# A change to a kernel

A Trainium2 kernel in raw Bass. Each change is traced through the code before it is run; then its result is given, and at the end why.

## The inputs

From the reference program:

~~~python
D_MODEL = 1024
BATCH = 1
SEQ = 1024
DEPTH = 1
CHUNK = 64
SSM_GROUP = 16
D_SSM = D_MODEL // 4
SSM_GROUPS = D_SSM // SSM_GROUP
SSM_STATE = 64
DT_MIN = 0.001
DT_MAX = 0.1
D_POOL = D_MODEL // 2
POOL_WINDOWS = (2, 4, 8, 16)
POOL_GROUPS = len(POOL_WINDOWS)
POOL_GC = D_POOL // POOL_GROUPS
POOL_MAX = max(POOL_WINDOWS)
D_IN = D_SSM + D_POOL + 2 * D_MODEL
N_EXPERT_GROUPS = 4
EXPERTS_PER_GROUP = 8
N_EXPERTS = N_EXPERT_GROUPS * EXPERTS_PER_GROUP
TOP_K_FINE = 2
D_EXPERT = D_MODEL // 2
N_MOD = 6
EPS = 1e-6
kernel_name = "hybrid_s5_pool_hiermoe_block"
~~~

The reference program's inputs, by name, type and shape:

~~~text
x: float32 [1, 1024, 1024]
c: float32 [1, 1024]
w_mod: float32 [1, 1024, 6144]
b_mod: float32 [1, 6144]
norm1_g: float32 [1, 1024]
w_in: float32 [1, 1024, 2816]
b_in: float32 [1, 2816]
ssm_lam_re: float32 [1, 16, 64]
ssm_lam_im: float32 [1, 16, 64]
ssm_log_dt: float32 [1, 16]
ssm_b_re: float32 [1, 16, 64, 16]
ssm_b_im: float32 [1, 16, 64, 16]
ssm_c_re: float32 [1, 16, 16, 64]
ssm_c_im: float32 [1, 16, 16, 64]
ssm_d: float32 [1, 256]
ssm_w_glu: float32 [1, 256, 256]
ssm_b_glu: float32 [1, 256]
pool_w: float32 [1, 4, 128, 128]
pool_scale: float32 [1, 512]
w_proj_ssm: float32 [1, 256, 1024]
w_proj_pool: float32 [1, 512, 1024]
w_out: float32 [1, 1024, 1024]
norm2_g: float32 [1, 1024]
router_coarse_w: float32 [1, 1024, 4]
router_coarse_b: float32 [1, 4]
router_fine_w: float32 [1, 1024, 32]
router_fine_b: float32 [1, 32]
moe_w_gate: float32 [1, 32, 1024, 512]
moe_w_up: float32 [1, 32, 1024, 512]
moe_w_down: float32 [1, 32, 512, 1024]
norm_f_g: float32 [1024]
~~~

## The kernel

This version passes the check below. Parts that the changes do not touch are left out, as marked.

~~~python
from contextlib import ExitStack
import numpy as np
import concourse.bass as bass
from concourse import mybir
ALU = mybir.AluOpType
ACT = mybir.ActivationFunctionType
AX = mybir.AxisListType
F32 = mybir.dt.float32
I32 = mybir.dt.int32
ds = bass.ds
P = 128
D = 1024
SEQ = 1024
J = SEQ // P
KD = D // P
HALF = 512
D_SSM, D_POOL = 256, 512
G, CH, ST = 16, 16, 64
WINDOWS = (2, 4, 8, 16)
NG, EPG = 4, 8
NE = NG * EPG
# ... lines 22 to 28 stand in the diff
V_BMOD, V_N1, V_N2, V_BIN, V_PSC, V_BGLU, V_C, V_ROWS = 0, 48, 56, 64, 86, 90, 92, 100
A_UT = 0
A_WRING = 8192
A_BT = 11264
# ... lines 33 to 41 left out
A_WOUT = A_POOL
A_ROUTE = A_WOUT + 8192
ARENA = A_SIN + 2048
def program(nc, a):
    ctx = ExitStack()
    sems = {}
    def sem(name):
        if name not in sems:
            sems[name] = ctx.enter_context(nc.semaphore(name))
        return sems[name]
    def sb(name, shape, dt=F32):
        return ctx.enter_context(nc.sbuf_tensor(name, shape, dt))
# ... lines 54 to 70 stand in the diff
        ypos = sb("ypos", [P, 2 * J], I32)
        def ar(off, n):
            return arena[:, off:off + n]
        h = H[:, :].rearrange("p (j d) -> p j d", j=J)
        uT = ar(A_UT, 8192).rearrange("p (k t) -> p k t", k=KD)
        wring = [ar(A_WRING + 1536 * s, 1536) for s in range(2)]
        wgate = [w[:, 0:1024].rearrange("p (k n) -> p k n", k=KD) for w in wring]
        wproj = [w[:, 1024:1536].rearrange("p (k n) -> p k n", k=4) for w in wring]
        bT = ar(A_BT, 4096).rearrange("p (g t) -> p g t", g=4)
        merged = ar(A_MERGED, 8192).rearrange("p (k t) -> p k t", k=KD)
        wsp = ar(A_WSP, 6144).rearrange("p (k n) -> p k n", k=KD)
        pool_buf = [ar(A_POOL + 1032 * i, 1032).rearrange("p (j c) -> p j c", j=J) for i in range(3)]
        cos_t = ar(A_COS, 2048).rearrange("p (g c) -> p g c", g=G)
        Xs = ar(A_COS, 2064).rearrange("p (g c) -> p g c", g=G)
        Tm = ar(A_T, 2048).rearrange("p (g n) -> p g n", g=G)
        CA = ar(A_CA, 2304).rearrange("p (g t h) -> p g t h", g=G, t=9)
        BPT = ar(A_BPT, 2048).rearrange("p (g n) -> p g n", g=G)
        yT = ar(A_BPT, 2048).rearrange("p (k t) -> p k t", k=2)
        sin_t = ar(A_SIN, 2048).rearrange("p (g c) -> p g c", g=G)
        zT = ar(A_SIN, 2048).rearrange("p (k t) -> p k t", k=2)
        modw = [ar(A_BT, 2048), ar(A_BT + 2048, 2048), ar(A_TMP, 2048)]
        modw = [m.rearrange("p (k n) -> p k n", k=KD) for m in modw]
        wout = ar(A_WOUT, 8192).rearrange("p (k n) -> p k n", k=KD)
        BP = ar(A_UT, 2048).rearrange("p (g n) -> p g n", g=G)
        ptmp = ar(A_UT + 2048, 2304)
        K0 = arena[0:CH, A_UT + 4352:A_UT + 8192].rearrange("p (g n) -> p g n", g=G)
        B_st, B_sw, C_st, C_sw = (work[:, 256 * i:256 * i + 256].rearrange("p (g h) -> p g h", g=G) for i in range(4))
        C_rows = work[:, 1024:1536].rearrange("p (s b n) -> p s b n", s=2, b=2)
        lam_rows = work[0:G, 1536:1792].rearrange("p (s n) -> p s n", s=2)
        pw_re = work[:, 1792:1936].rearrange("p (g t) -> p g t", g=G)
        pw_im = work[:, 1936:2080].rearrange("p (g t) -> p g t", g=G)
        Bb_st = work[:, 2080:2336].rearrange("p (g h) -> p g h", g=G)
        Bb_sw = work[:, 2336:2592].rearrange("p (g h) -> p g h", g=G)
        t16 = work[:, 2592:3456].rearrange("p (v g) -> p v g", g=G)
        vrows = ar(A_POOL, P)
        tab_tmp = ar(A_POOL + P, 1024).rearrange("p (g c) -> p g c", g=G)
# ... lines 107 to 111 left out
        SB = H[:, 6144:8192].rearrange("p (g c) -> p g c", g=G)
        Ysp = H[:, 4096:6144].rearrange("p (j g h) -> p j g h", j=J, g=G)
        gate1_bc, S2_bc, A2_bc = (work[:, 1024 * i:1024 * i + 1024] for i in range(3))
        slotw = [ar(12288 * s, 12288) for s in range(RING)]
# ... lines 116 to 133 stand in the diff
        ssq, rstd = small[:, 32:40], small[:, 40:48]
        half_neg = small[:, 48:49]
        phase_r8 = route[:, 0:16]
# ... lines 137 to 154 stand in the diff
        later = table(P)
        L = per_tile(NG + NE)
        rsc = table(8 * J).rearrange("p (v j) -> p v j", j=J)
        falling = table(EPG)
        g_hot, cdiff, cexp = per_tile(NG), per_tile(NG), per_tile(NG)
        fsel4 = per_tile(NE).rearrange("p j (i g) -> p j i g", g=NG)
        fsel, fdiff = per_tile(EPG), table(J)
        hot = [per_tile(EPG), per_tile(EPG)]
        wpick = table(2 * J).rearrange("p (k j) -> p k j", k=2)
        pick = [per_tile(NE), per_tile(NE)]
        M_all, M_before = table(J * NE), table(J * NE)
# ... lines 166 to 173 stand in the diff
        oh_hi = table(2 * J * MAX_TILES).rearrange("p (i s) -> p i s", s=MAX_TILES)
        wsave = small[:, 56:72].rearrange("p (k j) -> p k j", k=2)
        x_v = a["x"].rearrange("b (c j) d -> (b c) j d", j=J)
        out_v = a["out"].rearrange("b (c j) d -> (b c) j d", j=J)
        u2_v = u2_rows.rearrange("(c j) d -> c j d", j=J)
# ... lines 179 to 186 left out
        GP0 = D_SSM + D_POOL + D
# ... lines 188 to 190 left out
        def bcast(ap, n):
            return ap.rearrange("(o n) -> o n", o=1).to_broadcast([P, n]) if len(ap.shape) == 1 else ap.to_broadcast([P, n])
        wglu = sb("wglu", [P, 2 * D_SSM])[:, :].rearrange("p (k n) -> p k n", k=2)
        wpool = sb("wpool", [P, 4 * P])[:, :].rearrange("p (k n) -> p k n", k=4)
        NMOD1 = 2 * D // MODC
        NMOD = 6 * D // MODC
        FREE_NE = NE - RING
        def stand(eng, name):
            eng.sem_inc(sem("stood_" + name), 1)
        block = ctx.enter_context(nc.Block())
        @block.sync
        def _(sp):
            def load(dst, src, name):
                sp.dma_start(dst, src).then_inc(sem(name), 16)
            at = 0
            for name in ("b_mod", "norm1_g", "norm2_g", "b_in", "pool_scale", "ssm_b_glu", "c"):
                src = rows128(a[name])
                load(vrows[at:at + src.shape[0], :], src, "vrows_in")
                at += src.shape[0]
            for s, name in enumerate(("ssm_lam_re", "ssm_lam_im")):
                for half in range(2):
                    load(lam_rows[:, s, ST * half:ST * half + ST],
                         a[name].rearrange("l g p -> (l g) p"), "ssm_in")
            load(t16[:, 0, :], bcast(a["ssm_log_dt"], G), "ssm_in")
# ... lines 215 to 220 left out
            for q in range(4):
                load(h[:, 2 * q:2 * q + 2, :], x_v[:, 2 * q:2 * q + 2, :], f"x_in{q}")
            for i in range(NMOD1):
                if i >= RING:
                    sp.wait_ge(sem("modw_used"), i - RING + 1)
                load(modw[i % RING], wmod_v[:, :, MODC * i:MODC * i + MODC], f"modw_in{i % RING}")
            load(wsp[:, :, 0:D_SSM], win_v[:, :, 0:D_SSM], "wsp_in")
            load(wsp[:, :, D_SSM:768], win_v[:, :, D_SSM:768], "wsp_pool_in")
            load(d_bc, bcast(a["ssm_d"], D_SSM), "bias_in")
            load(bu_bc, bcast(a["b_in"][:, 0:D_SSM], D_SSM), "bias_in")
            for i in range(NMOD1, NMOD):
                sp.wait_ge(sem("modw_used"), i - RING + 1)
                load(modw[i % RING], wmod_v[:, :, MODC * i:MODC * i + MODC], f"modw_in{i % RING}")
            load(wglu, a["ssm_w_glu"].rearrange("l (k p) n -> p (l k) n", p=P), "wglu_in")
            load(wpool, a["pool_w"].rearrange("l g c d -> c (l g) d"), "wpool_in")
            load(rbias[:, 0:NG], bcast(a["router_coarse_b"], NG), "rbias_in")
            load(rbias[:, NG:NG + NE], bcast(a["router_fine_b"], NE), "rbias_in")
            def gate_weights(item, step2, s, wait):
                proj_v, nk, first = (wps_v, 2, GS0) if step2 else (wpp_v, 4, GP0)
                if wait is not None:
                    sp.wait_ge(sem("gate_mm"), wait)
                sp.dma_start(wgate[s], win_v[:, :, ds(item * 128 + (first - step2 * D), P)]).then_inc(sem(f"wring_in{s}"), 16)
                sp.dma_start(wproj[s][:, 0:nk, :], proj_v[:, :, ds(item * 128 - step2 * D, P)]).then_inc(sem(f"wproj_in{s}"), 16)
            for s in range(2):
                gate_weights(s, 0, s, None)
            with sp.Fori(1, KD // 2) as n:
                for s in range(2):
                    gate_weights(n * 2 + s, 0, s, n * 4 + (2 * s - 2))
            with sp.Fori(KD // 2, KD) as n:
                for s in range(2):
                    gate_weights(n * 2 + s, 1, s, n * 4 + (2 * s - 2))
            sp.wait_ge(sem("z_done"), 4)
            load(wout, wout_v, "wout_in")
            load(h, x_v, "x_again")
            load(u2t[0], bcast(a["norm2_g"], D), "n2_in")
            sp.wait_ge(sem("gate_mm"), 4 * KD)
            load(rw[:, :, 0:NG], a["router_coarse_w"].rearrange("l (k p) n -> p (l k) n", p=P), "rw_in")
            load(rw[:, :, NG:NG + NE], a["router_fine_w"].rearrange("l (k p) n -> p (l k) n", p=P), "rw_in")
            def load_expert(e, s):
                sp.dma_start(e_gate[s], eg_v[ds(e, 1)].rearrange("e p k n -> p (e k) n")).then_inc(sem(f"gateup_in{s}"), 16)
                sp.dma_start(e_up[s], eu_v[ds(e, 1)].rearrange("e p k n -> p (e k) n")).then_inc(sem(f"gateup_in{s}"), 16)
# ... lines 262 to 269 stand in the diff
            for s in range(2):
                sp.wait_ge(sem(f"u2_out{s}"), 16 * (J // 2))
            load_expert(2, 2)
            def next_expert(e, s):
                last = sp.value_load(tstart_i[0:1, ds(e - (RING - 1), 1)], min_val=1, max_val=MAX_TILES)
                sp.wait_ge(sem("tiles_done"), last)
                load_expert(e, s)
            with sp.Fori(1, NE // RING) as n:
                for s in range(RING):
# ... lines 279 to 284 stand in the diff
            def step(ins):
                own[0] += 1
                ins.then_inc(sem("pool_step"), 1)
                pool.wait_ge(sem("pool_step"), own[0])
            gp = nc.gpsimd
            gp.memset(ident[:, :], 0.0)
            gp.memset(ones[:, :], 1.0)
            gp.memset(half_neg, -0.5)
            gp.memset(nsgn, 1.0)
            step(gp.memset(sgn, -1.0))
            step(gp.memset(nsgn[ST:P, :], -1.0))
            step(gp.memset(sgn[ST:P, :], 1.0))
# ... lines 297 to 304 stand in the diff
                        allow_small_or_imprecise_dtypes=True)
            step(gp.memset(slot_tok[:, :], 0))
            for w in range(4):
                last = gp.tensor_scalar(pool_rcp[:, w], pool_rcp[:, w], float(WINDOWS[w]), None, ALU.min)
            last.then_inc(sem("consts_done"), 1)
            pool.wait_ge(sem("ms1_done"), 1)
            gp.tensor_tensor(rstd, rstd, half_neg.to_broadcast([P, J]), ALU.pow).then_inc(sem("rstd1_done"), 1)
            pool.wait_ge(sem("in_evac"), 12)
# ... lines 313 to 324 stand in the diff
                gp.tensor_tensor(rstd[:, j:j + 1], rstd[:, j:j + 1], half_neg, ALU.pow).then_inc(sem("rstd2_done"), 1)
            pool.wait_ge(sem("wout_done"), J)
            step(gp.memset(later, 1.0))
            gp.affine_select(out=later, in_=later, compare_op=ALU.is_gt, fill=0.0,
                             base=0, pattern=[[1, P]], channel_multiplier=-1).then_inc(sem("later_done"), 1)
            pool.wait_ge(sem("routed"), 1)
            for s in range(2):
                pool.wait_ge(sem(f"u2_out{s}"), 16 * (J // 2))
            gp.memset(idx_now[:, :], 0).then_inc(sem("x_rows_used"), 1)
# ... lines 334 to 344 stand in the diff
                    if t >= 2:
                        pool.wait_ge(sem("combined"), t - 1)
                    for k in range(2):
                        n = (2 * t + k) % 4
                        gp.indirect_dma_start(ycomb[n], None, y_rows, bass.IndirectOffsetOnAxis(
                            ap=ypos[:, J * k + t:J * k + t + 1], axis=0)).then_inc(sem(f"ycomb_in{n}"), 16)
                if t:
                    j = t - 1
                    pool.wait_ge(sem("ssq3_done"), j + 1)
                    step(gp.tensor_scalar(rstd[:, j:j + 1], ssq[:, j:j + 1], 1.0 / D, EPS, ALU.mult, ALU.add))
                    gp.tensor_tensor(rstd[:, j:j + 1], rstd[:, j:j + 1], half_neg, ALU.pow).then_inc(sem("rstd3_done"), 1)
        @block.tensor
        def _(pe):
            mm, tp = nc.tensor.matmul, nc.tensor.transpose
            def group(out, pairs):
                for i, (lhsT, rhs) in enumerate(pairs):
                    last = mm(out, lhsT, rhs, start=(i == 0), stop=(i == len(pairs) - 1))
                return last
            pe.wait_ge(sem("ident_done"), 1)
            pe.wait_ge(sem("vrows_in"), 16 * 7)
            tp(ps[:, 0, 0:V_ROWS], vrows[0:V_ROWS, :], ident[0:V_ROWS, 0:V_ROWS]).then_inc(sem("vec_mm"), 1)
            pe.wait_ge(sem("ssm_in"), 16 * 13)
            for s in range(2):
                tp(ps[:, 2, G * s:G * s + G], lam_rows[:, s, :], ident[0:G, 0:G])
            for s in range(2):
                for b in range(2):
                    last = tp(ps[:, 1, 256 * s + 128 * b:256 * s + 128 * b + 128], C_rows[:, s, b, :], ident[:, :])
            last.then_inc(sem("param_mm"), 1)
            def mod_columns(first, last_chunk, bank):
                for i in range(first, last_chunk):
                    pe.wait_ge(sem(f"modw_in{i % RING}"), 16 * (i // RING + 1))
                    for b in range(2):
                        last = group(ps[:, bank, 2 * i + b:2 * i + b + 1],
                                     [(modw[i % RING][:, k, 128 * b:128 * b + 128], csil[:, k:k + 1]) for k in range(KD)])
# ... lines 379 to 382 left out
            for g in range(G):
                last = mm(ps[0:CH, 2 + g // 4, 128 * (g % 4):128 * (g % 4) + 128], Bb_st[:, g, :], CA[:, g, 0:8, :],
# ... lines 385 to 406 left out
            def pool_project(gi):
# ... lines 408 to 410 left out
                for half in range(2):
                    group(ps[:, 4 + 2 * (gi % 2) + half, :],
                          [(wsp[:, k, col:col + 128], uT[:, k, HALF * half:HALF * half + HALF]) for k in range(KD)]).then_inc(sem("px_mm"), 1)
# ... lines 414 to 446 left out
            def gate_pair(n, step2):
                rhs, nk = (zT, 2) if step2 else (bT, 4)
                for s in range(2):
                    pe.wait_ge(sem(f"wring_in{s}"), n * 16 + 16 * (1 + 4 * step2))
                    pe.wait_ge(sem(f"wproj_in{s}"), n * 16 + 16 * (1 + 4 * step2))
                    for half in range(2):
# ... lines 453 to 456 left out
                        group(ps[:, 5 + 2 * half, :], [(wproj[s][:, k, :], rhs[:, k, cols]) for k in range(nk)]).then_inc(sem("proj_mm"), 1)
                        group(ps[:, 4 + 2 * half, :], [(wgate[s][:, k, :], uT[:, k, cols]) for k in range(KD)]).then_inc(sem("gate_mm"), 1)
# ... lines 459 to 470 left out
            for cb in range(2):
                for half in range(2):
                    for j in range(4):
                        last = tp(ps[:, 2 * cb + half, 128 * j:128 * j + 128],
                                  Ysp[:, 4 * half + j, 8 * cb:8 * cb + 8].rearrange("p g h -> p (g h)"), ident[:, :])
# ... lines 476 to 478 left out
            for ob in range(2):
                for half in range(2):
                    group(ps[:, 2 * ob + half, :], [(wglu[:, k, 128 * ob:128 * ob + 128], yT[:, k, HALF * half:HALF * half + HALF])
                                                   for k in range(2)]).then_inc(sem("glu_mm"), 1)
            pe.wait_ge(sem("z_done"), 4)
            with pe.Fori(0, KD // 2) as n:
                gate_pair(n, 1)
            pe.wait_ge(sem("mul_done"), 4 * KD + 2)
            for q in range(6):
                last = mm(ps[:, q, :], ones[:, :], work[:, HALF * q:HALF * q + HALF], start=True, stop=True)
# ... lines 489 to 492 left out
            for t in range(J + 2):
                if t < J:
                    if t >= 2:
                        pe.wait_ge(sem("h_psum_read"), 2 * (t - 1))
                    for half in range(2):
                        last = group(ps[:, 2 * (t % 2) + half, :],
                                     [(merged[:, k, 128 * t:128 * t + 128], wout[:, k, HALF * half:HALF * half + HALF]) for k in range(KD)])
                    last.then_inc(sem("wout_done"), 1)
                if 1 <= t <= J:
# ... lines 502 to 504 left out
                    for k in range(KD):
                        last = tp(ps[:, 4 + k // 4, 128 * (k % 4):128 * (k % 4) + 128], u2t[(t - 1) % 2][:, 128 * k:128 * k + 128], ident[:, :])
                    last.then_inc(sem("u2t_mm"), 1)
                if t >= 2:
                    j = t - 2
                    pe.wait_ge(sem("u2t_evac"), 2 * (j + 1))
                    group(ps[:, 6, (NG + NE) * j:(NG + NE) * (j + 1)],
                          [(u2T[j % 2][:, k, :], rw[:, k, :]) for k in range(KD)]).then_inc(sem("router_mm"), 1)
            pe.wait_ge(sem("picks_done"), 1)
# ... lines 514 to 570 stand in the diff
            act.wait_ge(sem("vec_done"), 1)
            fn(csil, vec[:, V_C:V_C + 8], ACT.Sigmoid).then_inc(sem("csig_done"), 1)
            for j in range(J):
# ... lines 574 to 576 left out
                fn(sg[:, :], h[:, j, :], ACT.Square, accum_out=ssq[:, j:j + 1]).then_inc(sem("ssq1_done"), 1)
            act.wait_ge(sem("k0_mm"), 1)
            act.wait_ge(sem("k0_zero"), 1)
            for q in range(4):
                fn(K0[:, 4 * q:4 * q + 4, 112:240], ps[0:CH, 2 + q, :].rearrange("p (g n) -> p g n", g=4), ACT.Copy).then_inc(sem("k0_evac"), 1)
# ... lines 582 to 585 left out
            for q in range(4):
                fn(BPT[:, 4 * q:4 * q + 4, :], ps[:, 2 + q, :].rearrange("p (g n) -> p g n", g=4), ACT.Copy).then_inc(sem("bpt_evac"), 1)
            act.wait_ge(sem("mod1_done"), 1)
            act.wait_ge(sem("t_in"), 16 * J)
            for half in range(2):
                for k in range(0, KD, 2):
                    n = KD * half + k
                    act.wait_ge(sem("ut_mm"), n + 1)
                    fn(uT[:, k, HALF * half:HALF * half + HALF], ps[:, n % 4, :], ACT.Identity,
                       scale=A1[:, k:k + 1], bias=S1[:, k:k + 1]).then_inc(sem("ut_act"), 1)
            def pool_in(gi):
# ... lines 597 to 600 left out
                for half in range(2):
                    act.wait_ge(sem("px_mm"), 2 * gi + half + 1)
                    fn(pool_buf[0][:, 4 * half:4 * half + 4, 1:P + 1],
                       ps[:, 4 + 2 * (gi % 2) + half, :].rearrange("p (j c) -> p j c", j=4), ACT.Identity,
                       bias=vec[:, V_BIN + 2 + 3 - gi:V_BIN + 3 + 3 - gi]).then_inc(sem("gate_bank_free"), 1)
            def pool_out(gi):
# ... lines 607 to 609 left out
                for half in range(2):
                    fn(bT[:, 3 - gi, HALF * half:HALF * half + HALF], ps[:, 2 * (gi % 2) + half, :], ACT.Copy,
                       scale=vec[:, V_PSC + 3 - gi:V_PSC + 4 - gi]).then_inc(sem("bt_evac"), 1)
            pool_in(0)
            for q in range(4):
                act.wait_ge(sem("v_mm"), q + 1)
                fn(V[:, 4 * q:4 * q + 4, :], ps[:, q, :].rearrange("p (g n) -> p g n", g=4), ACT.Copy).then_inc(sem("v_evac"), 1)
            pool_in(1)
            for q in range(4):
# ... lines 619 to 621 left out
                fn(SA[:, dst, :], src, ACT.Copy).then_inc(sem("in_evac"), 1)
                fn(SB[0:ST, dst, :], src[ST:P], ACT.Copy).then_inc(sem("in_evac"), 1)
                fn(SB[ST:P, dst, :], src[0:ST], ACT.Copy).then_inc(sem("in_evac"), 1)
# ... lines 625 to 629 left out
            def gate_pair(n, step2):
                for s in range(2):
                    for half in range(2):
                        it = n * 4 + (2 * s + half + 16 * step2)
                        act.wait_ge(sem("gate_mm"), it + 1)
                        act.wait_ge(sem("mul_done"), it + 1)
                        stand(act, "act")
# ... lines 637 to 645 stand in the diff
            act.wait_ge(sem("y_evac"), 1)
            fn(gtmp, Y_flat, ACT.Square).then_inc(sem("ysq_done"), 1)
            act.wait_ge(sem("gelu_arg"), 1)
            fn(gtmp, gtmp, ACT.Sigmoid, scale=2.0 * (2.0 / np.pi) ** 0.5).then_inc(sem("gelu_sig"), 1)
            gate_pair(3, 0)
            for cb in range(2):
                for half in range(2):
                    act.wait_ge(sem("yt_mm"), 2 * cb + half + 1)
                    fn(yT[:, cb, HALF * half:HALF * half + HALF], ps[:, 2 * cb + half, :], ACT.Copy).then_inc(sem("yt_evac"), 1)
            for ob in range(2):
                for half in range(2):
# ... lines 657 to 660 left out
                    fn(sg[:, HALF * half:HALF * half + HALF], ps[:, 2 * ob + half, :], ACT.Sigmoid,
                       bias=vec[:, V_BGLU + ob:V_BGLU + ob + 1]).then_inc(sem("glu_sig"), 1)
            act.wait_ge(sem("z_done"), 4)
            with act.Fori(0, KD // 2) as n:
                gate_pair(n, 1)
            def second_norm(j):
# ... lines 667 to 669 left out
                fn(sg[:, :], h[:, j, :], ACT.Square, accum_out=ssq[:, j:j + 1]).then_inc(sem("ssq2_done"), 1)
            def rows_out(j):
# ... lines 672 to 676 left out
                for b in range(2):
                    fn(u2T[j % 2][:, 4 * b:4 * b + 4, :], ps[:, 4 + b, :].rearrange("p (k t) -> p k t", k=4), ACT.Copy).then_inc(sem("u2t_evac"), 1)
# ... lines 679 to 684 left out
            fn(cexp, cdiff, ACT.Exp).then_inc(sem("coarse_exp"), 1)
            act.wait_ge(sem("fine_diff"), 1)
            fn(wpick[:, 0, :], fdiff, ACT.Sigmoid, scale=-1.0)
# ... lines 688 to 708 stand in the diff
                if j:
                    act.wait_ge(sem("ssq3_done"), j)
                fn(sg[:, :], h[:, j, :], ACT.Square, accum_out=ssq[:, j:j + 1]).then_inc(sem("ssq3_done"), 1)
# ... lines 712 to 718 left out
        def _(dve):
            v = nc.vector
            own = [0]
            def step(ins):
                own[0] += 1
                ins.then_inc(sem("dve_step"), 1)
                dve.wait_ge(sem("dve_step"), own[0])
            def tt(out, in0, in1, op):
                return v.tensor_tensor(out, in0, in1, op)
            def bc(ap, axis, n):
                ap = ap.unsqueeze(axis)
                shape = list(ap.shape)
                shape[axis] = n
                return ap.to_broadcast(shape)
# ... lines 733 to 741 left out
            v.tensor_copy(work[:, 512:1024], ps[:, 1, :])
# ... lines 743 to 878 left out
            for q in range(4):
                dve.wait_ge(sem("u_mm"), 2 * q + 2)
                tt(U[:, :, 2 * q:2 * q + 2, :].rearrange("p g j h -> p j g h"),
                   ps[:, q, :].rearrange("p (j g h) -> p j g h", j=2, g=G),
                   bc(bu_bc.rearrange("p (g h) -> p g h", g=G), 1, 2), ALU.add).then_inc(sem("u_evac"), 1)
# ... lines 884 to 886 left out
            tt(gate2, ps[:, 7, 40:48], vec[:, V_BMOD + 40:V_BMOD + 48], ALU.add).then_inc(sem("mod2_done"), 1)
# ... lines 888 to 914 left out
            v.memset(small[:, 51:52], 0.0).then_inc(sem("mul_done"), 2)
# ... lines 916 to 955 left out
            for ob in range(2):
                for half in range(2):
                    dve.wait_ge(sem("glu_sig"), 2 * ob + half + 1)
                    cols = slice(HALF * half, HALF * half + HALF)
                    tt(zT[:, ob, cols], yT[:, ob, cols], sg[:, cols], ALU.mult).then_inc(sem("z_done"), 1)
            with dve.Fori(0, KD // 2) as n:
# ... lines 962 to 964 left out
            v.tensor_copy(work[:, 0:2048], ps[:, 0:4, :].rearrange("p b n -> p (b n)"))
            v.scalar_tensor_tensor(A2_bc, ps[:, 4:6, :].rearrange("p b n -> p (b n)"), 1.0, u2t[0], ALU.add, ALU.mult)
            step(v.memset(small[:, 51:52], 0.0))
            v.memset(small[:, 51:52], 0.0).then_inc(sem("mod_rows_done"), 1)
            dve.wait_ge(sem("x_again"), 16)
            hs = [0]
            for t in range(J + 1):
                if t < J:
# ... lines 973 to 976 left out
                    for half in range(2):
                        cols = slice(HALF * half, HALF * half + HALF)
# ... lines 979 to 988 left out
            step(tt(L, ps[:, 6, 0:J * (NG + NE)].rearrange("p (j n) -> p j n", j=J), bc(rbias, 1, J), ALU.add))
            coarse, fine = L[:, :, 0:NG], L[:, :, NG:NG + NE].rearrange("p j (g i) -> p j g i", g=NG)
            m1, m2, mc, csum, t8 = (rsc[:, i, :] for i in range(5))
            def first_best(out, val, n, best, scratch):
                step(v.tensor_reduce(best, val, AX.X, ALU.max))
                step(tt(out, val, bc(best, 2, n), ALU.is_equal))
# ... lines 995 to 1001 stand in the diff
            step(v.tensor_reduce(fsel, fsel4, AX.X, ALU.add))
            first_best(hot[0], fsel, EPG, m1, t8)
            step(v.scalar_tensor_tensor(fsel, hot[0], -3.0e38, fsel, ALU.mult, ALU.add))
# ... lines 1005 to 1010 left out
            step(tt(wpick, wpick, bc(csum, 1, 2), ALU.mult))
            for k in range(2):
                step(tt(pick[k].rearrange("p j (g i) -> p j g i", g=NG), bc(g_hot, 3, EPG), bc(hot[k], 2, NG), ALU.mult))
            step(tt(M3, pick[0], pick[1], ALU.add))
            step(v.memset(Mb3[:, 0, :], 0.0))
# ... lines 1016 to 1024 stand in the diff
            step(v.tensor_tensor_scan(tstart[:, 1:NE + 1], ones[:, 0:NE], ntile, 0.0, ALU.mult, ALU.add))
            step(v.tensor_copy(tstart_i[:, :], tstart))
            for k in range(2):
                step(tt(Mp3, rank, pick[k], ALU.mult))
# ... lines 1029 to 1071 stand in the diff
                    for k in range(2):
                        n = (2 * t + k) % 4
                        dve.wait_ge(sem(f"ycomb_in{n}"), 16 * (t // 2 + 1))
                        ins = v.scalar_tensor_tensor(h[:, t, :], ycomb[n], wsave[:, k, t:t + 1], h[:, t, :], ALU.mult, ALU.add)
# ... lines 1076 to 1079 left out
                if t:
                    j = t - 1
                    dve.wait_ge(sem("rstd3_done"), j + 1)
                    v.scalar_tensor_tensor(h[:, j, :], h[:, j, :], rstd[:, j:j + 1], gf_bc[:, :], ALU.mult, ALU.mult).then_inc(sem("out_done"), 1)
_OUTS = [((1, SEQ, D), "float32")]
def kernel(**inputs):
# ... lines 1086 to 1091 left out
    for name, value in inputs.items():
        value = _np.ascontiguousarray(value)
        arrays[f"in_{name}_dram"] = value
        args[name] = nc.dram_tensor(f"in_{name}_dram", value.shape, _mybir.dt.from_np(value.dtype), kind="ExternalInput").ap()
    for shape, dtype in _OUTS:
        args["out"] = nc.dram_tensor("out_0_dram", shape, _mybir.dt.from_np(_np.dtype(dtype)), kind="ExternalOutput").ap()
# ... lines 1098 to 1100 left out
~~~

## The check

Each version is built for the chip and then run in the instruction-level simulator with its race detector on. The run must end, and the outputs must be finite and agree with the reference within bounds. A version can fail by a data race, a semaphore race, a deadlock, NaN or inf, wrong values, a read of memory that it has not written, or a refusal by the build. The simulator fills memory that was never written with NaN and refuses most reads of bytes that still belong to an earlier tile.

## Change 1, to the kernel above

~~~diff
--- before.py
+++ after.py
@@ -22,7 +22,7 @@
 DE = 512
 KE = DE // P
 EPS = 1e-6
-TS = 64
+TS = 128
 MAX_TILES = 2 * SEQ // TS + NE
 RING = 3
 MODC = 256
@@ -54,17 +54,17 @@
     with ctx:
         ps = ctx.enter_context(nc.psum_tensor("ps", [P, 8, HALF], F32))
         u2_rows = nc.dram_tensor("u2_rows", [SEQ, D], F32, kind="Internal").ap()
-        y_rows = nc.dram_tensor("y_rows", [(MAX_TILES + 1) * TS, D], F32, kind="Internal").ap()
+        y_rows = nc.dram_tensor("y_rows", [MAX_TILES * TS, D], F32, kind="Internal").ap()
         H = sb("H", [P, J * D])
         arena = sb("arena", [P, ARENA])
         work = sb("work", [P, 3456])
-        gf_bc = sb("gf_bc", [P, D])
+        gate2_bc = sb("gate2_bc", [P, D])
         ident = sb("ident", [P, P])
         ones = sb("ones", [P, P])
         vec = sb("vec", [P, V_ROWS])
         small = sb("small", [P, 96])
         bias_bc = sb("bias_bc", [P, 512])
-        route = sb("route", [P, 208])
+        route = sb("route", [P, 196])
         tstart_i = sb("tstart_i", [P, NE + 1], I32)
         slot_tok = sb("slot_tok", [P, MAX_TILES + 1], I32)
         idx_now = sb("idx_now", [P, 1], I32)
@@ -116,18 +116,16 @@
         e_gate = [w[:, 0:4096].rearrange("p (k n) -> p k n", k=KD) for w in slotw]
         e_up = [w[:, 4096:8192].rearrange("p (k n) -> p k n", k=KD) for w in slotw]
         e_down = [w[:, 8192:12288].rearrange("p (k n) -> p k n", k=KE) for w in slotw]
-        x_tile = work[0:TS, 0:1024]
-        y_tile = work[0:TS, 1024:2048]
-        xT = work[:, 2048:2560].rearrange("p (k t) -> p k t", k=KD)
-        yTe = work[:, 2560:3072].rearrange("p (k t) -> p k t", k=KD)
-        silu_b = work[:, 3072:3200].rearrange("p (b t) -> p b t", b=2)
-        actT = work[:, 3200:3456].rearrange("p (f t) -> p f t", f=KE)
+        x_tile, y_tile = work[:, 0:1024], work[:, 1024:2048]
+        xT = work[:, 2048:3072].rearrange("p (k t) -> p k t", k=KD)
+        gate2_diag = y_tile
         u2t = [ar(A_ROUTE + 1024 * i, 1024) for i in range(2)]
         u2T = [ar(A_ROUTE + 2048 + 1024 * i, 1024).rearrange("p (k t) -> p k t", k=KD) for i in range(2)]
         ROUTERW = KD * (NG + NE)
         rw = ar(A_ROUTE + 4096, ROUTERW).rearrange("p (k n) -> p k n", k=KD)
         assert A_ROUTE + 4096 + ROUTERW <= ARENA
-        aux = ar(24576, 6144)
+        AUX = A_ROUTE - 24576
+        aux = ar(24576, AUX)
         csil = small[:, 0:8]
         A1, S1 = small[:, 8:16], small[:, 16:24]
         gate2 = small[:, 24:32]
@@ -137,18 +135,21 @@
         sgn = small[:, 49:50]
         nsgn = small[:, 50:51]
         pool_rcp = route[:, 16:80].rearrange("p (w j c) -> p w j c", w=4, j=J)
-        iota64 = route[:, 80:144]
-        m64 = route[:, 144:160]
-        tokid = route[:, 160:168]
-        rbias = route[:, 168:204]
+        iota = route[:, 16:16 + TS]
+        tokid = route[:, 144:152]
+        rbias = route[:, 152:188]
+        whole = route[:, 188:196]
         sg = sb("sg", [P, 2 * HALF])
+        hidden = sg[:, 0:DE]
+        hiddenT = sg[:, DE:2 * DE].rearrange("p (f t) -> p f t", f=KE)
         ycomb = [ar(1024 * i, 1024) for i in range(4)]
+        gf_bc = ar(12288 * 2, D)
         gtmp, Y_flat = H[:, 6144:8192], H[:, 4096:6144]
         m_buf = [1, 2, 1, 2]
         aux_at = [0]
         def table(n):
             aux_at[0] += n
-            assert aux_at[0] <= 6144
+            assert aux_at[0] <= AUX
             return aux[:, aux_at[0] - n:aux_at[0]]
         def per_tile(n):
             return table(J * n).rearrange("p (j n) -> p j n", j=J)
@@ -166,8 +167,8 @@
         M3, Mb3 = (m.rearrange("p (j e) -> p j e", j=J) for m in (M_all, M_before))
         Mp3 = per_tile(NE)
         M_total, ntile, tstart = table(NE), table(NE), table(NE + 1)
-        cmp_t = table(16 * NE).rearrange("p (e m) -> p e m", m=16)
-        cmp_r = table(15 * 2 * J).rearrange("p (e m) -> p e m", m=15)
+        cmp_t = table(8 * NE).rearrange("p (e m) -> p e m", m=8)
+        cmp_r = table(7 * 2 * J).rearrange("p (e m) -> p e m", m=7)
         fl = table(2 * J)
         rk, hi = (table(2 * J).rearrange("p (k j) -> p k j", k=2) for _ in range(2))
         oh_lo = table(2 * J * TS).rearrange("p (i s) -> p i s", s=TS)
@@ -262,8 +263,6 @@
                 sp.dma_start(e_down[s], ed_v[ds(e, 1)].rearrange("e p k n -> p (e k) n")).then_inc(sem(f"down_in{s}"), 16)
             load_expert(0, 0)
             sp.wait_ge(sem("mod_rows_done"), 1)
-            sp.wait_ge(sem("y_rows_out"), 16)
-            load(gf_bc[:, :], bcast(a["norm_f_g"], D), "gf_in")
             sp.wait_ge(sem("wout_done"), J)
             load_expert(1, 1)
             sp.wait_ge(sem("routed"), 1)
@@ -279,6 +278,9 @@
                     next_expert(n * RING + s, s)
             for e in range(NE // RING * RING, NE):
                 next_expert(e, e % RING)
+            last = sp.value_load(tstart_i[0:1, NE - 2:NE - 1], min_val=1, max_val=MAX_TILES)
+            sp.wait_ge(sem("tiles_done"), last)
+            load(gf_bc, bcast(a["norm_f_g"], D), "gf_in")
         @block.gpsimd
         def _(pool):
             own = [0]
@@ -297,8 +299,7 @@
             gp.affine_select(out=ident[:, :], in_=ident[:, :], compare_op=ALU.not_equal, fill=1.0,
                              base=0, pattern=[[-1, P]], channel_multiplier=1).then_inc(sem("ident_done"), 1)
             gp.memset(K0, 0.0).then_inc(sem("k0_zero"), 1)
-            gp.iota(iota64, [[1, TS]], base=0, channel_multiplier=0, allow_small_or_imprecise_dtypes=True)
-            gp.iota(m64, [[TS, 16]], base=0, channel_multiplier=0, allow_small_or_imprecise_dtypes=True)
+            gp.iota(whole, [[TS, 8]], base=0, channel_multiplier=0, allow_small_or_imprecise_dtypes=True)
             gp.iota(tokid, [[1, J]], base=0, channel_multiplier=J, allow_small_or_imprecise_dtypes=True)
             for w in range(4):
                 gp.iota(pool_rcp[:, w], [[1, J], [J, 2]], base=1, channel_multiplier=0,
@@ -313,12 +314,13 @@
             gp.tensor_tensor(SA, SA, cos_t, ALU.mult)
             step(gp.tensor_tensor(SB, SB, sin_t, ALU.mult))
             gp.tensor_tensor(SA, SA, SB, ALU.subtract).then_inc(sem("turned"), 1)
-            gp.memset(gf_bc[:, :], 0.0).then_inc(sem("zeros_ready"), 1)
+            gp.memset(gate2_bc[:, :], 0.0).then_inc(sem("zeros_ready"), 1)
             pool.wait_ge(sem("z_swapped"), 2)
             step(gp.tensor_tensor(SB, SB, cos_t, ALU.mult))
             step(gp.tensor_tensor(SA, SA, sin_t, ALU.mult))
             step(gp.memset(Xs[:, :, 0:1], 0.0))
             gp.tensor_tensor(Xs[:, :, 1:P + 1], SB, SA, ALU.add).then_inc(sem("state_done"), 1)
+            gp.iota(iota, [[1, TS]], base=0, channel_multiplier=0, allow_small_or_imprecise_dtypes=True)
             for j in range(J):
                 pool.wait_ge(sem("ssq2_done"), j + 1)
                 step(gp.tensor_scalar(rstd[:, j:j + 1], ssq[:, j:j + 1], 1.0 / D, EPS, ALU.mult, ALU.add))
@@ -334,11 +336,11 @@
             n_tiles = pool.value_load(tstart_i[0:1, NE:NE + 1], min_val=NE, max_val=MAX_TILES)
             with pool.Fori(0, n_tiles + 1) as g:
                 pool.wait_ge(sem("x_rows_used"), g + 1)
-                gp.tensor_copy(idx_now[0:TS, :], slot_tok[0:TS, ds(g, 1)]).then_inc(sem("idx_ready"), 1)
+                gp.tensor_copy(idx_now[:, :], slot_tok[:, ds(g, 1)]).then_inc(sem("idx_ready"), 1)
                 pool.wait_ge(sem("idx_ready"), g + 1)
                 stand(pool, "pool")
-                gp.indirect_dma_start(x_tile, None, u2_rows, bass.IndirectOffsetOnAxis(ap=idx_now[0:TS, 0:1], axis=0)).then_inc(sem("x_rows_in"), 16)
-            pool.wait_ge(sem("y_rows_out"), n_tiles * 16 + 32)
+                gp.indirect_dma_start(x_tile, None, u2_rows, bass.IndirectOffsetOnAxis(ap=idx_now[:, 0:1], axis=0)).then_inc(sem("x_rows_in"), 16)
+            pool.wait_ge(sem("y_rows_out"), n_tiles * 16 + 16)
             stand(pool, "pool")
             for t in range(J + 1):
                 if t < J:
@@ -514,57 +516,74 @@
             pe.wait_ge(sem("later_done"), 1)
             group(ps[:, 7, 0:J * NE], [(later, M_all), (ones[:, :], M_before)])
             mm(ps[:, 7, J * NE:J * NE + NE], ones[:, :], M_total, start=True, stop=True).then_inc(sem("rank_mm"), 1)
+            pe.wait_ge(sem("gate2_diag_done"), 1)
+            for q in range(2):
+                last = mm(ps[:, 4 + q, :], ones[:, :], gate2_diag[:, HALF * q:HALF * q + HALF], start=True, stop=True)
+            last.then_inc(sem("gate2_mm"), 1)
             pe.wait_ge(sem("onehots_done"), 1)
-            group(ps[0:TS, 0, 0:MAX_TILES], [(oh_lo[:, i, :], oh_hi[:, i, :]) for i in range(2 * J)]).then_inc(sem("slot_mm"), 1)
+            group(ps[:, 0, 0:MAX_TILES], [(oh_lo[:, i, :], oh_hi[:, i, :]) for i in range(2 * J)]).then_inc(sem("slot_mm"), 1)
+            def gate(g, s):
+                pe.wait_ge(sem("xt_ready"), g * 2 + 2)
+                group(ps[:, 0, :], [(xT[:, k, :], e_gate[s][:, k, :]) for k in range(KD)]).then_inc(sem("gate_done"), 1)
+            def up(s):
+                group(ps[:, 1, :], [(xT[:, k, :], e_up[s][:, k, :]) for k in range(KD)]).then_inc(sem("up_done"), 1)
             def transpose_x(g1):
                 pe.wait_ge(sem("x_rows_in"), g1 * 16)
+                for k in range(KD):
+                    last = tp(ps[:, 4 + k // 4, 128 * (k % 4):128 * (k % 4) + 128], x_tile[:, 128 * k:128 * k + 128], ident[:, :])
+                last.then_inc(sem("x_rows_used"), 1)
+            def transpose_hidden(g):
+                pe.wait_ge(sem("hidden_ready"), g)
+                for f in range(KE):
+                    last = tp(ps[:, 6, 128 * f:128 * f + 128], hidden[:, 128 * f:128 * f + 128], ident[:, :])
+                last.then_inc(sem("hidden_used"), 1)
+            def down(g, s):
+                pe.wait_ge(sem("hiddent_ready"), g)
+                pe.wait_ge(sem("y_copied"), g)
+                for half in range(2):
+                    last = group(ps[:, 2 + half, :], [(hiddenT[:, f, :], e_down[s][:, f, HALF * half:HALF * half + HALF]) for f in range(KE)])
+                last.then_inc(sem("tiles_done"), 1)
+            def tile(g, s, s_before):
+                transpose_hidden(g)
+                gate(g, s)
+                up(s)
+                transpose_x(g + 2)
+                down(g, s_before)
+            def expert(e, s, n):
+                t0 = pe.value_load(tstart_i[0:1, ds(e, 1)], min_val=1, max_val=MAX_TILES)
+                t1 = pe.value_load(tstart_i[0:1, ds(e + 1, 1)], min_val=1, max_val=MAX_TILES)
+                transpose_hidden(t0)
+                pe.wait_ge(sem(f"gateup_in{s}"), n * 32 + 32)
                 stand(pe, "pe")
-                for k in range(KD):
-                    last = tp(ps[:, 3, TS * k:TS * k + TS], x_tile[:, 128 * k:128 * k + 128], ident[0:TS, 0:TS])
-                last.then_inc(sem("x_rows_used"), 1)
-            def transpose_y(g):
-                pe.wait_ge(sem("yt_ready"), g + 1)
-                stand(pe, "pe")
-                for k in range(KD):
-                    last = tp(ps[0:TS, 4 + k // 4, 128 * (k % 4):128 * (k % 4) + 128], yTe[:, k, :], ident[:, :])
-                last.then_inc(sem("y_mm2"), 1)
-            def expert(e, s, n):
-                t0 = pe.value_load(tstart_i[0:1, ds(e, 1)], min_val=0, max_val=MAX_TILES)
-                t1 = pe.value_load(tstart_i[0:1, ds(e + 1, 1)], min_val=1, max_val=MAX_TILES)
-                pe.wait_ge(sem(f"gateup_in{s}"), n * 32 + 32)
+                gate(t0, s)
+                up(s)
+                transpose_x(t0 + 2)
+                down(t0, (s - 1) % RING)
                 pe.wait_ge(sem(f"down_in{s}"), n * 16 + 16)
                 stand(pe, "pe")
-                with pe.Fori(t0, t1) as g:
-                    pe.wait_ge(sem("xt_ready"), g + 1)
-                    def gate_up(f):
-                        for w, at in ((e_gate[s], 0), (e_up[s], TS)):
-                            last = group(ps[:, f % 2, at:at + TS], [(w[:, k, 128 * f:128 * f + 128], xT[:, k, :]) for k in range(KD)])
-                        last.then_inc(sem("gu_mm"), 1)
-                    def down(f):
-                        pe.wait_ge(sem("act_ready"), g * KE + (f + 1))
-                        for b in range(KD):
-                            last = mm(ps[:, 2, TS * b:TS * b + TS], e_down[s][:, f, 128 * b:128 * b + 128], actT[:, f, :],
-                                      start=(f == 0 and b == 0), stop=(f == KE - 1), skip_group_check=True)
-                        return last
-                    gate_up(0)
-                    transpose_y(g)
-                    gate_up(1)
-                    down(0)
-                    gate_up(2)
-                    down(1)
-                    gate_up(3)
-                    down(2)
-                    transpose_x(g + 2)
-                    down(3).then_inc(sem("tiles_done"), 1)
+                with pe.If(t1 > t0 + 1):
+                    with pe.Fori(t0 + 1, t1) as g:
+                        tile(g, s, s)
             pe.wait_ge(sem("routed"), 1)
             n_tiles = pe.value_load(tstart_i[0:1, NE:NE + 1], min_val=NE, max_val=MAX_TILES)
+            t1 = pe.value_load(tstart_i[0:1, 1:2], min_val=1, max_val=MAX_TILES)
             transpose_x(1)
-            with pe.Fori(0, NE // RING) as n:
-                for s in range(RING):
-                    expert(n * RING + s, s, n)
-            for e in range(NE // RING * RING, NE):
-                expert(e, e % RING, NE // RING)
-            transpose_y(n_tiles)
+            pe.wait_ge(sem("gateup_in0"), 32)
+            gate(0, 0)
+            up(0)
+            transpose_x(2)
+            pe.wait_ge(sem("down_in0"), 16)
+            with pe.If(t1 > 1):
+                with pe.Fori(1, t1) as g:
+                    tile(g, 0, 0)
+            with pe.Fori(0, (NE - 1) // RING) as n:
+                expert(n * RING + 1, 1, n)
+                expert(n * RING + 2, 2, n)
+                expert(n * RING + 3, 0, n + 1)
+            for e in range((NE - 1) // RING * RING + 1, NE):
+                expert(e, e % RING, e // RING)
+            transpose_hidden(n_tiles)
+            down(n_tiles, (NE - 1) % RING)
         @block.scalar
         def _(act):
             fn = nc.scalar.activation
@@ -637,9 +656,9 @@
                         col = V_BIN + (6 if step2 else 14) + s
                         fn(sg[:, HALF * half:HALF * half + HALF], ps[:, 4 + 2 * half, :], ACT.Sigmoid,
                            bias=vec[:, ds(n * 2 + col, 1)] if not isinstance(n, int) else vec[:, n * 2 + col:n * 2 + col + 1]).then_inc(sem("gate_bank_free"), 1)
-            spare = y_rows[(NE + 1) * TS:, :].rearrange("(r p) d -> p r d", p=P)
+            spare = y_rows[NE * TS:, :].rearrange("(r p) d -> p r d", p=P)
             act.wait_ge(sem("zeros_ready"), 1)
-            act.dma_start(spare, gf_bc[:, :].unsqueeze(1).to_broadcast([P, spare.shape[1], D])).then_inc(sem("y_rows_out"), 16)
+            act.dma_start(spare, gate2_bc[:, :].unsqueeze(1).to_broadcast([P, spare.shape[1], D])).then_inc(sem("y_rows_out"), 16)
             with act.Fori(0, 2) as n:
                 gate_pair(n, 0)
             gate_pair(2, 0)
@@ -688,21 +707,22 @@
             fn(wpick[:, 1, :], fdiff, ACT.Sigmoid).then_inc(sem("fine_sig"), 1)
             act.wait_ge(sem("routed"), 1)
             n_tiles = act.value_load(tstart_i[0:1, NE:NE + 1], min_val=NE, max_val=MAX_TILES)
+            def silu(g):
+                act.wait_ge(sem("gate_done"), g + 1)
+                fn(hidden, ps[:, 0, :], ACT.Silu).then_inc(sem("silu_done"), 1)
+            def take_x(g1):
+                act.wait_ge(sem("x_rows_used"), g1 + 1)
+                fn(xT[:, 0:4, :], ps[:, 4, :].rearrange("p (k t) -> p k t", k=4), ACT.Copy).then_inc(sem("xt_ready"), 1)
             def rows_to_dram(g):
-                act.wait_ge(sem("y_mm2"), g + 1)
-                act.wait_ge(sem("y_rows_out"), g * 16 + 16)
-                fn(y_tile[:, 0:HALF], ps[0:TS, 4, :], ACT.Copy).then_inc(sem("y_copy_act"), 1)
-                act.wait_ge(sem("y_copy_act"), g + 1)
-                act.wait_ge(sem("y_copy_dve"), g + 1)
-                act.dma_start(y_rows[ds(g * TS, TS), :], y_tile).then_inc(sem("y_rows_out"), 16)
-            with act.Fori(0, n_tiles) as g:
-                for f in range(KE):
-                    act.wait_ge(sem("gu_mm"), g * KE + (f + 1))
-                    if f >= 2:
-                        act.wait_ge(sem("act_ready"), g * KE + (f - 1))
-                    fn(silu_b[:, f % 2, :], ps[:, f % 2, 0:TS], ACT.Silu).then_inc(sem("silu_done"), 1)
-                    if f == 0:
-                        rows_to_dram(g)
+                act.wait_ge(sem("y_copied"), g + 1)
+                act.dma_start(y_rows[ds((g - 1) * TS, TS), :], y_tile).then_inc(sem("y_rows_out"), 16)
+            take_x(1)
+            silu(0)
+            take_x(2)
+            with act.Fori(1, n_tiles) as g:
+                silu(g)
+                take_x(g + 2)
+                rows_to_dram(g)
             rows_to_dram(n_tiles)
             for j in range(J):
                 act.wait_ge(sem("combined"), j + 1)
@@ -995,7 +1015,7 @@
                 step(tt(out, out, bc(falling[:, 0:n], 1, J), ALU.mult))
                 step(v.tensor_reduce(scratch, out, AX.X, ALU.max))
                 step(tt(out, out, bc(scratch, 2, n), ALU.is_equal))
-            step(v.tensor_scalar(falling, iota64[:, 0:8], -1.0, 9.0, ALU.mult, ALU.add))
+            step(v.tensor_scalar(falling, iota[:, 0:8], -1.0, 9.0, ALU.mult, ALU.add))
             first_best(g_hot, coarse, NG, mc, t8)
             tt(cdiff, coarse, bc(mc, 2, NG), ALU.subtract).then_inc(sem("coarse_diff"), 1)
             step(tt(fsel4, fine.rearrange("p j g i -> p j i g"), bc(g_hot, 2, EPG), ALU.mult))
@@ -1016,9 +1036,12 @@
             for j in range(1, J):
                 step(tt(Mb3[:, j, :], Mb3[:, j - 1, :], M3[:, j - 1, :], ALU.add))
             tt(M_total, Mb3[:, J - 1, :], M3[:, J - 1, :], ALU.add).then_inc(sem("picks_done"), 1)
+            for b in range(KD):
+                last = v.tensor_scalar(gate2_diag[:, 128 * b:128 * b + 128], ident[:, :], gate2[:, b:b + 1], None, ALU.mult)
+            last.then_inc(sem("gate2_diag_done"), 1)
             dve.wait_ge(sem("rank_mm"), 1)
             rank = ps[:, 7, 0:J * NE].rearrange("p (j e) -> p j e", j=J)
-            step(tt(cmp_t, bc(ps[:, 7, J * NE:J * NE + NE], 2, 16), bc(m64, 1, NE), ALU.is_gt))
+            step(tt(cmp_t, bc(ps[:, 7, J * NE:J * NE + NE], 2, 8), bc(whole, 1, NE), ALU.is_gt))
             step(v.tensor_reduce(ntile, cmp_t, AX.X, ALU.add))
             step(v.tensor_scalar(ntile, ntile, 1.0, None, ALU.max))
             step(v.memset(tstart[:, 0:1], 0.0))
@@ -1029,43 +1052,53 @@
                 step(v.tensor_reduce(rk[:, k, :], Mp3, AX.X, ALU.add))
                 step(tt(Mp3, bc(tstart[:, 0:NE], 1, J), pick[k], ALU.mult))
                 step(v.tensor_reduce(hi[:, k, :], Mp3, AX.X, ALU.add))
-            step(tt(cmp_r, bc(rk.rearrange("p k j -> p (k j)"), 2, 15), bc(m64[:, 1:16], 1, 2 * J), ALU.is_ge))
+            step(tt(cmp_r, bc(rk.rearrange("p k j -> p (k j)"), 2, 7), bc(whole[:, 1:8], 1, 2 * J), ALU.is_ge))
             step(v.tensor_reduce(fl, cmp_r, AX.X, ALU.add))
             hi_f, rk_f = hi.rearrange("p k j -> p (k j)"), rk.rearrange("p k j -> p (k j)")
             step(tt(hi_f, hi_f, fl, ALU.add))
             step(v.scalar_tensor_tensor(rk_f, fl, -float(TS), rk_f, ALU.mult, ALU.add))
-            step(tt(oh_lo, bc(iota64, 1, 2 * J), bc(rk_f, 2, TS), ALU.is_equal))
-            step(tt(oh_hi, bc(iota64, 1, 2 * J), bc(hi_f, 2, MAX_TILES), ALU.is_equal))
+            step(tt(oh_lo, bc(iota, 1, 2 * J), bc(rk_f, 2, TS), ALU.is_equal))
+            step(tt(oh_hi, bc(iota[:, 0:MAX_TILES], 1, 2 * J), bc(hi_f, 2, MAX_TILES), ALU.is_equal))
             for k in range(2):
                 last = tt(oh_hi[:, J * k:J * k + J, :], oh_hi[:, J * k:J * k + J, :], bc(tokid, 2, MAX_TILES), ALU.mult)
             last.then_inc(sem("onehots_done"), 1)
-            step(v.tensor_scalar(fl, hi_f, float(TS), float(TS), ALU.mult, ALU.add))
+            step(v.tensor_scalar(fl, hi_f, float(TS), None, ALU.mult))
             step(tt(fl, fl, rk_f, ALU.add))
             step(v.tensor_copy(ypos[:, :], fl))
             step(v.tensor_copy(wsave, wpick))
-            v.memset(yTe, 0.0).then_inc(sem("yt_ready"), 1)
             dve.wait_ge(sem("slot_mm"), 1)
-            v.tensor_copy(slot_tok[0:TS, 0:MAX_TILES], ps[0:TS, 0, 0:MAX_TILES]).then_inc(sem("routed"), 1)
+            v.tensor_copy(slot_tok[:, 0:MAX_TILES], ps[:, 0, 0:MAX_TILES]).then_inc(sem("routed"), 1)
             dve.wait_ge(sem("routed"), 1)
             n_tiles = dve.value_load(tstart_i[0:1, NE:NE + 1], min_val=NE, max_val=MAX_TILES)
             def take_x(g1):
                 dve.wait_ge(sem("x_rows_used"), g1 + 1)
-                v.tensor_copy(xT, ps[:, 3, :].rearrange("p (k t) -> p k t", k=KD)).then_inc(sem("xt_ready"), 1)
-            def copy_rows(g):
-                dve.wait_ge(sem("y_mm2"), g + 1)
-                dve.wait_ge(sem("y_rows_out"), g * 16 + 16)
-                v.tensor_copy(y_tile[:, HALF:D], ps[0:TS, 5, :]).then_inc(sem("y_copy_dve"), 1)
+                v.tensor_copy(xT[:, 4:8, :], ps[:, 5, :].rearrange("p (k t) -> p k t", k=4)).then_inc(sem("xt_ready"), 1)
+            def times_up(g):
+                dve.wait_ge(sem("silu_done"), g + 1)
+                dve.wait_ge(sem("up_done"), g + 1)
+                tt(hidden, hidden, ps[:, 1, :], ALU.mult).then_inc(sem("hidden_ready"), 1)
+            def take_hidden(g):
+                dve.wait_ge(sem("hidden_used"), g)
+                v.tensor_copy(hiddenT, ps[:, 6, :].rearrange("p (f t) -> p f t", f=KE)).then_inc(sem("hiddent_ready"), 1)
+            def take_y(g):
+                dve.wait_ge(sem("tiles_done"), g)
+                dve.wait_ge(sem("y_rows_out"), g * 16)
+                tt(y_tile, ps[:, 2:4, :].rearrange("p b n -> p (b n)"), gate2_bc[:, :], ALU.mult).then_inc(sem("y_copied"), 1)
+            dve.wait_ge(sem("gate2_mm"), 1)
+            dve.wait_ge(sem("y_rows_out"), 16)
+            v.tensor_copy(gate2_bc[:, :], ps[:, 4:6, :].rearrange("p b n -> p (b n)")).then_inc(sem("gate2_rows"), 1)
+            dve.wait_ge(sem("gate2_rows"), 1)
+            v.memset(small[:, 51:52], 0.0).then_inc(sem("y_copied"), 1)
             take_x(1)
-            with dve.Fori(0, n_tiles) as g:
-                for f in range(KE):
-                    dve.wait_ge(sem("silu_done"), g * KE + (f + 1))
-                    tt(actT[:, f, :], silu_b[:, f % 2, :], ps[:, f % 2, TS:2 * TS], ALU.mult).then_inc(sem("act_ready"), 1)
-                    if f == 0:
-                        copy_rows(g)
+            times_up(0)
+            take_x(2)
+            with dve.Fori(1, n_tiles) as g:
+                take_hidden(g)
+                times_up(g)
                 take_x(g + 2)
-                dve.wait_ge(sem("tiles_done"), g + 1)
-                tt(yTe, ps[:, 2, :].rearrange("p (k t) -> p k t", k=KD), bc(gate2, 2, TS), ALU.mult).then_inc(sem("yt_ready"), 1)
-            copy_rows(n_tiles)
+                take_y(g)
+            take_hidden(n_tiles)
+            take_y(n_tiles)
             dve.wait_ge(sem("gf_in"), 16)
             for t in range(J + 1):
                 if t < J:
~~~

### Trace

1. The hunks in order.
 - TS goes 64 to 128, so MAX_TILES = 2048/128 + 32 = 48.
 - y_rows drops its leading pad tile. `gate2_bc` takes the old `gf_bc` allocation. route is 196 wide.
 - x_tile, y_tile, xT, gate2_diag (= y_tile) and AUX are redefined.
 - iota, whole, tokid, rbias, hidden/hiddenT in sg, and `gf_bc` in arena slot 2 are redefined. cmp_t and cmp_r shrink.
 - sync: the gf load moves to the end, behind tiles_done.
 - gpsimd: `whole` is made early, iota late; 128-row gathers; y_rows_out target n_tiles*16+16.
 - tensor: gate2 broadcast into banks 4 and 5, then a new tile pipeline on banks 0 to 6.
 - scalar: spare zeros from gate2_bc; silu, half of take_x, row stores.
 - vector: gate2_diag, new compare widths, ypos without the pad, then take_hidden, times_up, take_x, take_y.

2. Route columns: 16:144 iota, 144:152 tokid, 152:188 rbias (36 wide), 188:196 whole. They are disjoint except that iota covers pool_rcp (16:80). The late iota follows `z_swapped` and state_done. The vector readers of pool_rcp are in left-out lines, so that overlap stays undecided. The first iota reader is `falling`; rstd2_done is incremented on gpsimd after iota and leads to the router.

3. Aux: later 128, L 288, rsc 64, falling 8, hot/diff/exp 96, fsel4 256, fsel and fdiff 72, hot 128, wpick 16, pick 512, M 512, Mp3 256, totals 97, cmp_t 256, cmp_r 112, fl 16, rk/hi 32, oh_lo 16*128 = 2048, oh_hi 16*48 = 768. The sum is 5665. AUX depends on A_ROUTE, whose value is left out. The passing layout needed only the 6144 limit, and 5665 fits that too; no refusal is visible.

4. Routing arithmetic: an expert has at most 1024 tokens. Count > 128m for m = 0..7 gives up to 8 tiles, and rank >= 128..896 gives floor(rank/128). ypos = 128*hi + low, matching stores at (g-1)*TS starting at row 0. oh_lo as lhsT is 128 columns, so slot_mm writes 128 partitions by 48 columns, and slot_tok column 48 stays zero. The values hold.

5. Does gate2_diag give the right rows? ones.T @ diag puts gate2[p,b] at column 128b+p on every partition, the same channel map as the old `bc(gate2, 2, TS)`. Its readers on tensor wait for gate2_diag_done. gate2_bc is zeroed, read by the spare DMA, and overwritten only after `dve.wait_ge(sem("y_rows_out"), 16)`. That buffer is sound.

6. Expert slots: the last user of slot 2 is expert 29; gf waits for tiles_done >= tstart[30], so all its downs are finished. Expert 3 loads at tiles_done >= tstart[1], which expert(1) reaches at its down(t0), before needing slot 0 again. The wait gateup_in0 = (0+1)*32+32 = 64 matches the second load. Expert 31 waits 10*32+32 = 352 on slot 1: eleven loads of 32. No deadlock there.

7. Tile pipeline by hand. x_rows_used starts at 1 from the idx_now memset. Gather 0 gives x_rows_in 16; transpose_x(1) raises x_rows_used to 2; both take_x(1) raise xt_ready to 2, which gate(0) wants. Middle tile g: transpose_hidden(g) needs hidden_ready g, so silu and times_up of g-1 have read banks 0 and 1. transpose_x(g+2) follows gate(g), whose wait of 2g+2 means both halves of the previous take_x are done. down(g) waits y_copied g, so banks 2 and 3 are free. take_y(g) waits y_rows_out 16g. At the end, transpose_x(n_tiles+1) matches n_tiles+1 gathers, and stores total 16*n_tiles+16. Counts agree. Could take_x(g+2) on one engine fill the other's share of xt_ready? It needs transpose_x(g+2), which comes after the wait on the full 2g+2; no.

8. hiddenT: take_hidden(g) waits hidden_used g, and transpose_hidden(g) is queued after down(g-1), its last reader. The Trainium skill says matmuls complete in program order, so this closes. The same order protects the stationary reads of xT before x_rows_used.

9. Banks 4 and 5 at the start. `last.then_inc(sem("gate2_mm"), 1)` fills them. Their reader on vector is `v.tensor_copy(gate2_bc[:, :], ps[:, 4:6, :]...)`, with inc gate2_rows. In vector's program it comes after the slot_tok copy that increments routed, and after its own routed wait and value_load. Next writer: transpose_x(1), into `ps[:, 4 + k // 4, ...]`. Does anything hold it until that copy is done?

10. Before transpose_x(1) the tensor engine waits for routed = 1, then x_rows_in >= 16. Routed is incremented before the copy. x_rows_in comes from gpsimd, which waits for routed, u2_out, x_rows_used >= 1 (its own memset), and idx_ready. None comes from the gate2_bc copy. gate2_rows is waited on only by vector. y_copied = 1, which follows the copy, is first waited for by tensor in down(1), after transpose_x(1) and transpose_x(2). take_x(1) on vector is in order behind the copy, but it consumes transpose_x(1) and does not gate it. The removed `stand(pe, "pe")` is only an increment.

11. So the vector read of banks 4 and 5 and the tensor write of the same bytes have no path between them. The gather's latency of about 2 µs would probably let the copy finish first, but that is timing, not an ordering. The Trainium skill's PSUM page says engine accesses must be guarded by bank and quadrant; here the bytes themselves coincide on all partitions.

12. Remaining places: hidden is written by silu(g) after gate_done g+1, which follows transpose_hidden(g). Bank 6 is rewritten only after hidden_ready, behind take_hidden. PSUM writes from vector or scalar do not appear; the reads are legal.

13. Forecast: the race on banks 4 and 5 is the first fault, present on every schedule as a missing order. The iota/pool_rcp overlap is a second possible one of the same kind. Values and counts otherwise look right, so the race detector should be what stops the run.

Verdict before the run: it fails with a data race (chance of passing: 10 in 100).

### Result

The version failed with a data race.

~~~text
PsumBankConflict: PSUM bank conflict (core 0): PE WRITE(ps) and the earlier DVE READ(ps) both use PSUM bank 4, partitions 0-31, and nothing orders them: the earlier instruction is DVE instruction #513 and engine PE is only synchronized with DVE instructions through #512.
Prior Instruction I-4171 : DVE TensorCopy wait:S[y_rows_out]>=16 out=[dt.float32@gate2_bc_set:[[1024, 128], [1, 1024]]] in=[dt.float32@ps_set+2048:[[4096, 128], [1, 1024]]]  update:S[gate2_rows]++1
Current Instruction I-1969 :  PE Matmult wait:S[x_rows_in]>=16 out=[dt.float32@ps_set+2048:[[4096, 128], [1, 128]]] in=[dt.float32@ident_set:[[128, 128], [1, 128]], dt.float32@work_set:[[3456, 128], [1, 128]]] start_tensor_calc=True stop_tensor_calc=True is_transpose=True tile_size=(128, 128) tile_position=(0, 0) 
~~~

## Trying a fix

Steps 9 to 11 found this fault. DVE #513 is the `gate2_bc` copy (I-4171); PE I-1969 is the first transpose of `transpose_x(1)` into bank 4. PE is synchronized only through #512, consistent with `routed`. PE must wait for `gate2_rows`; bank 5 needs the same wait.

~~~diff
--- before.py
+++ after.py
@@ -568,4 +568,5 @@
             n_tiles = pe.value_load(tstart_i[0:1, NE:NE + 1], min_val=NE, max_val=MAX_TILES)
             t1 = pe.value_load(tstart_i[0:1, 1:2], min_val=1, max_val=MAX_TILES)
+            pe.wait_ge(sem("gate2_rows"), 1)
             transpose_x(1)
             pe.wait_ge(sem("gateup_in0"), 32)
~~~

The wait puts the vector copy of banks 4 and 5 before every transpose_x write. It cannot close a cycle: the copy needs gate2_mm, issued earlier on tensor, and y_rows_out from the early spare DMA. The semaphore rises once, so no count changes. Recounting the later banks, slots and semaphores finds no second fault; left-out lines and the tile loop, which had not yet run, carry the remaining risk. Chance of passing: 86 in 100.

The patched version passed the check.

The run confirms the cause: with `pe.wait_ge(sem("gate2_rows"), 1)` before `transpose_x(1)`, the check passes; the patched version was not run on a chip. The wait cures the fault, because it names the increment attached to the reading copy. It gives up only the overlap of that copy with the first transposes, which was the hazard. The change otherwise stays whole, and the printed lines show no second place to mend.

## Why change 1 failed

The deciding rule is on the PSUM page of the Trainium skill: guard by bank and quadrant, not by address. Before the change no gate2 broadcast went through PSUM, and `transpose_x` wrote bank 3.

A chip is exposed as well: the skill says colliding accesses are not arbitrated and raise an error, with wrong reads; a late copy could also read transposed x as gate2.

The trace in hindsight. The forecast was right. Steps 9 to 11 decided it: the reader in banks 4 and 5, the next writer, and every path into `transpose_x(1)`. Step 2 left the iota/pool_rcp overlap open because the vector readers are left out; the patched version keeps that overlap and the check accepts it. Step 3 rested on the left-out value of A_ROUTE; that the version built settles that the 5665 columns fit. The gather timing in step 11 is an estimate that no run measured.

To carry over. When a setup step borrows PSUM banks that a pipeline reuses, trace every wait before the pipeline's first write and check that one follows the completion of the setup's read; a semaphore raised earlier on the reading engine does not cover it.
